# A change to a kernel

A Trainium2 kernel in Tile. Each change is traced through the code before it is run; then its result is given, and at the end why.

## The reference

~~~python
import jax, jax.numpy as jnp
from jax import lax
import numpy as np
D_MODEL = 1024
BATCH = 1
SEQ = 512
DEPTH = 1
DEC_BATCH = 1
DEC_SEQ = 1024
PAST_LEN = 128
D_MIX = D_MODEL
D_ATTN = D_MIX // 2
D_POOL = D_MIX - D_ATTN
HEAD_DIM = 64
N_HEADS = D_ATTN // HEAD_DIM
N_KV_HEADS = 2
GROUP = N_HEADS // N_KV_HEADS
D_Q = N_HEADS * HEAD_DIM
D_KV = N_KV_HEADS * HEAD_DIM
POOL_WINDOWS = (2, 4, 8, 16)
N_POOL_GROUPS = len(POOL_WINDOWS)
POOL_GROUP_DIM = D_POOL // N_POOL_GROUPS
D_IN = D_Q + 2 * D_KV + D_POOL
D_FF = 4 * D_MODEL
GRID_W = 64
ROPE_THETA = 10000.0
Q_BLOCK = 128
EPS = 1e-6
N_MOD = 6
kernel_name = "hymba_attn_pool_encoder"
def _rmsnorm(x, g):
    xf = x.astype(jnp.float32)
    y = xf * lax.rsqrt(jnp.mean(xf * xf, axis=-1, keepdims=True) + EPS) * g.astype(jnp.float32)
    return y.astype(x.dtype)
def _axial_rope_tables(seq_len):
    rows = seq_len // GRID_W
    row_idx = jnp.repeat(jnp.arange(rows, dtype=jnp.float32), GRID_W)
    col_idx = jnp.tile(jnp.arange(GRID_W, dtype=jnp.float32), rows)
    n_freq = HEAD_DIM // 4
    inv_freq = 1.0 / (ROPE_THETA ** (jnp.arange(n_freq, dtype=jnp.float32) / n_freq))
    ang = jnp.concatenate([row_idx[:, None] * inv_freq, col_idx[:, None] * inv_freq], axis=-1)
    return jnp.cos(ang), jnp.sin(ang)
def _apply_rope(x, cos, sin):
    xf = x.astype(jnp.float32)
    x1, x2 = xf[..., :HEAD_DIM // 2], xf[..., HEAD_DIM // 2:]
    c = cos[None, :, None, :]
    s = sin[None, :, None, :]
    return jnp.concatenate([x1 * c - x2 * s, x2 * c + x1 * s], axis=-1).astype(x.dtype)
def _attention(q, k, v):
    b, s = q.shape[0], q.shape[1]
    nblk = s // Q_BLOCK
    qb = q.reshape(b, nblk, Q_BLOCK, N_KV_HEADS, GROUP, HEAD_DIM).transpose(1, 0, 2, 3, 4, 5)
    scale = HEAD_DIM ** -0.5
    def block(qblk):
        sc = jnp.einsum('bqkgd,bskd->bkgqs', qblk, k).astype(jnp.float32) * scale
        p = jax.nn.softmax(sc, axis=-1).astype(v.dtype)
        return jnp.einsum('bkgqs,bskd->bqkgd', p, v)
    ob = lax.map(block, qb)
    return ob.transpose(1, 0, 2, 3, 4, 5).reshape(b, s, D_Q)
def _multiscale_pool(u, w_pool, pool_scale):
    b, s, _ = u.shape
    uf = u.reshape(b, s, N_POOL_GROUPS, POOL_GROUP_DIM).astype(jnp.float32)
    cs = jnp.concatenate([jnp.zeros((b, 1, N_POOL_GROUPS, POOL_GROUP_DIM), jnp.float32),
                          jnp.cumsum(uf, axis=1)], axis=1)
    t = jnp.arange(s)
    pooled = []
    for gi, w in enumerate(POOL_WINDOWS):
        lo = jnp.clip(t - w // 2, 0, s)
        hi = jnp.clip(t - w // 2 + w, 0, s)
        csg = cs[:, :, gi, :]
        cnt = (hi - lo).astype(jnp.float32)[None, :, None]
        pooled.append((csg[:, hi, :] - csg[:, lo, :]) / cnt)
    pooled = jnp.stack(pooled, axis=2)
    mixed = (pooled - uf).astype(u.dtype)
    out = jnp.einsum('bsgc,gcd->bsgd', mixed, w_pool).reshape(b, s, D_POOL)
    return out * pool_scale
def _layer(x, c, w_ada, b_ada, g_pre_mix, g_post_mix, g_pre_mlp, g_post_mlp,
           w_in, g_q, g_k, w_pool, pool_scale, w_out, w_ff1, w_ff2):
    b, s, _ = x.shape
    mod = (jax.nn.silu(c) @ w_ada + b_ada).reshape(b, N_MOD, 1, D_MODEL)
    shift_a, scale_a, gate_a = mod[:, 0], mod[:, 1], mod[:, 2]
    shift_m, scale_m, gate_m = mod[:, 3], mod[:, 4], mod[:, 5]
    h = _rmsnorm(x, g_pre_mix) * (1.0 + scale_a) + shift_a
    proj = h @ w_in
    q = proj[..., :D_Q].reshape(b, s, N_HEADS, HEAD_DIM)
    k = proj[..., D_Q:D_Q + D_KV].reshape(b, s, N_KV_HEADS, HEAD_DIM)
    v = proj[..., D_Q + D_KV:D_Q + 2 * D_KV].reshape(b, s, N_KV_HEADS, HEAD_DIM)
    u = proj[..., D_Q + 2 * D_KV:]
    cos, sin = _axial_rope_tables(s)
    q = _apply_rope(_rmsnorm(q, g_q), cos, sin)
    k = _apply_rope(_rmsnorm(k, g_k), cos, sin)
    a = _attention(q, k, v)
    p = _multiscale_pool(u, w_pool, pool_scale)
    mix = jnp.concatenate([a, p], axis=-1) @ w_out
    x = x + gate_a * _rmsnorm(mix, g_post_mix)
    h = _rmsnorm(x, g_pre_mlp) * (1.0 + scale_m) + shift_m
    f = jnp.square(jax.nn.relu(h @ w_ff1)) @ w_ff2
    x = x + gate_m * _rmsnorm(f, g_post_mlp)
    return x
def setup_inputs(seed: int = 0) -> dict:
    key = jax.random.key(seed)
    ks = jax.random.split(key, 20)
    f32 = jnp.float32
    def nrm(k, shape, scale):
        return jax.random.normal(k, shape, f32) * scale
    def gain(k, shape):
        return 1.0 + 0.02 * jax.random.normal(k, shape, f32)
    return {
        "x_prompt": nrm(ks[0], (BATCH, SEQ, D_MODEL), 1.0),
        "x_sample": nrm(ks[1], (DEC_BATCH, DEC_SEQ, D_MODEL), 1.0),
        "c_prompt": nrm(ks[2], (BATCH, D_MODEL), 1.0),
        "c_sample": nrm(ks[3], (DEC_BATCH, D_MODEL), 1.0),
        "w_ada": nrm(ks[4], (DEPTH, D_MODEL, N_MOD * D_MODEL), 0.5 * D_MODEL ** -0.5),
        "b_ada": nrm(ks[5], (DEPTH, N_MOD * D_MODEL), 0.01),
        "g_pre_mix": gain(ks[6], (DEPTH, D_MODEL)),
        "g_post_mix": gain(ks[7], (DEPTH, D_MODEL)),
        "g_pre_mlp": gain(ks[8], (DEPTH, D_MODEL)),
        "g_post_mlp": gain(ks[9], (DEPTH, D_MODEL)),
        "w_in": nrm(ks[10], (DEPTH, D_MODEL, D_IN), D_MODEL ** -0.5),
        "g_q": gain(ks[11], (DEPTH, HEAD_DIM)),
        "g_k": gain(ks[12], (DEPTH, HEAD_DIM)),
        "w_pool": nrm(ks[13], (DEPTH, N_POOL_GROUPS, POOL_GROUP_DIM, POOL_GROUP_DIM), POOL_GROUP_DIM ** -0.5),
        "pool_scale": gain(ks[14], (DEPTH, D_POOL)),
        "w_out": nrm(ks[15], (DEPTH, D_MIX, D_MODEL), D_MIX ** -0.5),
        "w_ff1": nrm(ks[16], (DEPTH, D_MODEL, D_FF), D_MODEL ** -0.5),
        "w_ff2": nrm(ks[17], (DEPTH, D_FF, D_MODEL), D_FF ** -0.5),
    }
def reference(x_prompt, x_sample, c_prompt, c_sample, w_ada, b_ada, g_pre_mix, g_post_mix,
              g_pre_mlp, g_post_mlp, w_in, g_q, g_k, w_pool, pool_scale, w_out, w_ff1, w_ff2):
    y_prompt = x_prompt
    y_sample = x_sample
    for l in range(DEPTH):
        y_prompt = _layer(y_prompt, c_prompt, w_ada[l], b_ada[l], g_pre_mix[l], g_post_mix[l],
                          g_pre_mlp[l], g_post_mlp[l], w_in[l], g_q[l], g_k[l], w_pool[l],
                          pool_scale[l], w_out[l], w_ff1[l], w_ff2[l])
        y_sample = _layer(y_sample, c_sample, w_ada[l], b_ada[l], g_pre_mix[l], g_post_mix[l],
                          g_pre_mlp[l], g_post_mlp[l], w_in[l], g_q[l], g_k[l], w_pool[l],
                          pool_scale[l], w_out[l], w_ff1[l], w_ff2[l])
    return (y_prompt, y_sample)
_first_inputs = setup_inputs
def setup_inputs(seed=0):
    import zlib
    import numpy as np
    out = dict(_first_inputs(seed))
    spreads = {}
    factors = {'b_ada': 3.901,
     'g_pre_mix': 8.0,
     'g_post_mix': 23.143,
     'g_pre_mlp': 98.729,
     'g_post_mlp': 105.773,
     'g_q': 118.64,
     'g_k': 121.396,
     'pool_scale': 68.161}
    for name, (base, spread) in spreads.items():
        noise = np.random.default_rng([zlib.crc32(name.encode()), seed]).standard_normal(out[name].shape)
        drawn = base * np.exp(spread * noise) if base else spread * noise
        out[name] = __import__('jax').numpy.asarray(drawn.astype(out[name].dtype))
    for name, factor in factors.items():
        out[name] = (out[name] * factor).astype(out[name].dtype)
    return out
_drawn_inputs = setup_inputs
def setup_inputs(seed=0):
    import zlib
    import numpy as np
    out = dict(_drawn_inputs(seed))
    spreads = {}
    factors = {'g_pre_mlp': 2.675, 'g_post_mlp': 2.771, 'g_q': 8.0, 'g_k': 8.0}
    for name, (base, spread) in spreads.items():
        noise = np.random.default_rng([zlib.crc32(name.encode()), seed]).standard_normal(out[name].shape)
        drawn = base * np.exp(spread * noise) if base else spread * noise
        out[name] = __import__('jax').numpy.asarray(drawn.astype(out[name].dtype))
    for name, factor in factors.items():
        out[name] = (out[name] * factor).astype(out[name].dtype)
    return out
~~~

## The kernel

This version passes the check below. Parts that the changes do not touch are left out, as marked.

~~~python
from contextlib import ExitStack
import concourse.bass as bass
import concourse.tile as tile
from concourse import mybir
from concourse._compat import with_exitstack
F32 = mybir.dt.float32
F32R = mybir.dt.float32r
I32 = mybir.dt.int32
BF16 = mybir.dt.bfloat16
AF = mybir.ActivationFunctionType
AL = mybir.AluOpType
AX = mybir.AxisListType
PSUM = bass.MemoryType.PSUM
KB = 8
# ... lines 15 to 19 left out
def weave(fg, bgs):
    credit = [0.0] * len(bgs)
    for _ in fg:
        for i, (bg, rate) in enumerate(bgs):
            credit[i] += rate
            while credit[i] >= 1.0:
                credit[i] -= 1.0
                next(bg, None)
def drain(g):
    for _ in g:
        pass
def chain(*gs):
    for g in gs:
        yield from g
@with_exitstack
def hymba_encoder_layer(ctx, tc, xp, xs, ns_, vec, gqk, rope, edge, ident_in, w_ada_c,
                        w_in_k, w_in, w_pool, w_out, w_ff1, w_ff2, yp, ys):
    nc = tc.nc
    T = {0: 512, 1: 1024}
    NH = {0: 1, 1: 2}
    X = {0: xp, 1: xs}
    Y = {0: yp, 1: ys}
    def open_pool(name, bufs=1, **kw):
        g = tc.tile_pool(name=name, bufs=bufs, reuse_waits="tile", **kw)
        p = g.__enter__()
        return p, (lambda: g.__exit__(None, None, None))
    def open_each(prefix, n, **kw):
        ps = [open_pool(f"{prefix}{i}", **kw) for i in range(n)]
# ... lines 48 to 51 left out
    const = ctx.enter_context(tc.tile_pool(name="const", bufs=1))
    rpool = ctx.enter_context(tc.tile_pool(name="rpool", bufs=2))
    st_p = ctx.enter_context(tc.tile_pool(name="stats", bufs=2))
    dram = ctx.enter_context(tc.tile_pool(name="dram", bufs=1, space=bass.MemoryType.DRAM))
    ps_mm = ctx.enter_context(tc.tile_pool(name="ps_mm", bufs=2, space=PSUM))
# ... lines 57 to 59 left out
    ps_m = ctx.enter_context(tc.tile_pool(name="ps_m", bufs=1, space=PSUM))
# ... lines 61 to 63 left out
    x1_d = {c: dram.tile([8, 128, T[c]], F32, name=f"x1_d{c}") for c in (0, 1)}
    dma = nc.sync.dma_start
    put = nc.scalar.dma_start
    vt = const.tile([128, NV], F32, name="vt")
    dma(vt, vec)
    ident = const.tile([128, 128], F32, name="ident")
    dma(ident, ident_in)
    ones = const.tile([128, 128], F32, name="ones")
    nc.vector.memset(ones, 1.0)
    mod = const.tile([128, 48, 2], F32, name="mod")
    a_mix = const.tile([128, KB, 2], F32, name="a_mix")
    a_mlp = const.tile([128, KB, 2], F32, name="a_mlp")
    gg_mix = const.tile([128, KB, 2], F32, name="gg_mix")
    gg_mlp = const.tile([128, KB, 2], F32, name="gg_mlp")
    edge_t = const.tile([128, 4, 2, 8], F32, name="edge_t")
    wp = const.tile([128, 4, 128], F32, name="wp")
    def bvec(off, n):
        return vt[:, off:off + n].unsqueeze(2).to_broadcast([128, n, 2])
    sc = const.tile([128, 2, KB], F32, name="sc")
    cvt = vt[:, V_C:V_C + 16].rearrange("p (c k) -> p c k", c=2)
    nc.scalar.activation(out=sc, in_=cvt, func=AF.Exp, scale=-1.0)
    nc.vector.tensor_scalar(sc, sc, 1.0, None, op0=AL.add)
    nc.vector.reciprocal(sc, sc)
    nc.vector.tensor_tensor(sc, sc, cvt, AL.mult)
    def load_raw(src, n=1024):
        r = rpool.tile([128, 1024], F32, tag="raw", name="raw")
# ... lines 90 to 104 stand in the diff
    def next_w():
# ... lines 106 to 111 stand in the diff
            nc.tensor.matmul(ps, lhsT=wh[:, k, :], rhs=ah, start=(i == 0), stop=False)
            nc.tensor.matmul(ps, lhsT=wh[:, k, :], rhs=al, start=False, stop=False)
            nc.tensor.matmul(ps, lhsT=wl[:, k, :], rhs=ah, start=False, stop=(i == len(ks) - 1))
            if i % 2 or i == len(ks) - 1:
                yield
    def rsqrt_small(out, ms, shape, pool, tag):
        t = pool.tile(shape, F32, tag=tag + "t", name="rs_t")
        nc.vector.tensor_scalar(out.bitcast(I32), ms.bitcast(I32), -0.5, MAGIC, op0=AL.mult, op1=AL.add)
        for _ in range(3):
# ... lines 121 to 150 stand in the diff
        nc.scalar.activation(out=hh, in_=xt, func=AF.Copy)
        nc.vector.tensor_tensor(hl, xt, hh.bitcast(F32), AL.subtract)
    def gemv_part(c, jb, r, cb, out):
        nc.vector.tensor_tensor_reduce(out=out, in0=r, in1=cb, op0=AL.mult, op1=AL.add,
                                       scale=1.0, scalar=0.0, accum_out=mod[:, jb, c:c + 1])
    def mod_mix(c, k):
        mc = mod[:, k:k + 9:8, c]
# ... lines 158 to 165 stand in the diff
                j0 = jb - 7
                mc = mod[:, j0:j0 + 8, c]
                nc.vector.tensor_tensor(mc, mc, vt[:, V_B + j0:V_B + j0 + 8], AL.add)
                if j0 == 16:
                    nc.vector.tensor_tensor(gg_mix[:, :, c], mc, vt[:, V_GQM:V_GQM + 8], AL.mult)
                if j0 == 32:
                    nc.vector.scalar_tensor_tensor(a_mlp[:, :, c], mc, 1.0, vt[:, V_GPL:V_GPL + 8],
                                                   op0=AL.add, op1=AL.mult)
                if j0 == 40:
                    nc.vector.tensor_tensor(gg_mlp[:, :, c], mc, vt[:, V_GQL:V_GQL + 8], AL.mult)
            yield
    def make_cb(c, cb):
        for hf in range(2):
            m = ps_m.tile([128, 512], F32, tag="m", name="cbm")
            for k in range(4):
                kb = hf * 4 + k
                nc.tensor.matmul(m[:, k * 128:(k + 1) * 128],
                                 lhsT=sc[:, c, kb:kb + 1].to_broadcast([128, 128]), rhs=ident,
                                 start=True, stop=True)
            nc.scalar.activation(out=cb[:, hf * 512:(hf + 1) * 512], in_=m, func=AF.Copy)
    attc, attc_close = open_pool("attc", side="right")
    inp, inp_close = open_pool("inp", side="right")
    attp, attp_close = open_pool("attp", side="right")
    pq, pq_close = open_pool("pq", side="right")
    pa, pa_close = open_pool("pa")
# ... lines 191 to 196 left out
    cb0 = inp.tile([128, 1024], F32, name="cb0")
    tabs = inp.tile([128, 4, 8, 64], F32, name="tabs")
    def tmp(name, tag):
        return inp.tile([128, 512], F32, tag=tag, name=name, bufs=1 if tag == "ub" else 2)
# ... lines 201 to 222 left out
    def pre_norm(hf):
        ms = st_p.tile([128, 4], F32, tag="pn_ms", name="pn_ms")
# ... lines 225 to 234 left out
    def make_h(c, hf, pool):
        R = R_t[c, hf]
# ... lines 237 to 245 left out
    def evac(ps, t=None):
        t = st_p.tile([128, 512], F32, tag="ss", name="xT") if t is None else t
        nc.scalar.activation(out=t, in_=ps, func=AF.Copy)
        return t
    def natural(xT, pool=None, tag="t", out=None):
        t = (pool or ps_t).tile([128, 512], F32, tag=tag, name="nat") if out is None else out
# ... lines 252 to 254 left out
    def qk_post(c, hf, xT, blk):
        is_q = blk < 4
        n_post[0] += 1
        t = natural(xT, ps_m, "m") if n_post[0] % 2 else natural(xT, out=s2[:, 512:1024])
        yield
        sq = st_p.tile([128, 512], F32, tag="sq", name="sqh")
        nc.scalar.activation(out=sq, in_=t, func=AF.Square)
        ms = st_p.tile([128, 8], F32, tag="qms", name="qms")
        nc.vector.tensor_reduce(ms, sq.rearrange("p (g d) -> p g d", d=64), AX.X, AL.add)
        nc.vector.tensor_scalar(ms, ms, 1.0 / 64.0, EPS, op0=AL.mult, op1=AL.add)
        rs = st_p.tile([128, 8], F32, tag="qrs", name="qrs")
        rsqrt_small(rs, ms, [128, 8], st_p, "q")
        yield
        y = tmp("y", "y")
        nc.vector.tensor_tensor(y.rearrange("p (g d) -> p g d", d=64), t.rearrange("p (g d) -> p g d", d=64),
                                rs.unsqueeze(2).to_broadcast([128, 8, 64]), AL.mult)
        b0 = hf * 4
        tC = tabs[:, 0 if is_q else 2, b0:b0 + 4, :].unsqueeze(2).to_broadcast([128, 4, 2, 64])
# ... lines 273 to 281 stand in the diff
        hl = inp.tile([128, 2, 512], F32R, tag="rh", name="rh", bufs=2)
        nc.scalar.activation(out=hl[:, 0], in_=tt, func=AF.Copy)
        nc.vector.tensor_tensor(hl[:, 1], tt, hl[:, 0].bitcast(F32), AL.subtract)
        sl = slice(hf * 512, (hf + 1) * 512)
        if is_q:
            for h in range(2):
                put(q_d[c][blk, :, h, :, sl], hl[h * 64:h * 64 + 64].bitcast(F32))
        else:
            for p in range(2):
                for h in range(2):
                    put(kst[c][p * 64:p * 64 + 64, h, sl], hl[h * 64:h * 64 + 64, p].bitcast(F32))
        yield
    def v_post(c, hf, xT):
# ... lines 295 to 298 left out
        nc.scalar.activation(out=vh, in_=tv, func=AF.Copy)
        nc.vector.tensor_tensor(vl, tv, vh.bitcast(F32), AL.subtract)
        yield
    u_t = {}
    def u_evac(c, hf, ps, g):
# ... lines 304 to 309 left out
            u_t[c, g] = u
        nc.scalar.activation(out=u_t[c, g][:, 8 + hf * 512:8 + (hf + 1) * 512], in_=ps, func=AF.Copy)
    def u_post(c, g):
        u = u_t[c, g]
        w = 2 << g
        hw = w // 2
        for f in range(NH[c]):
            t0 = f * 512
            cur, off, width, step = u, 8 + t0 - hw, 512 + w - 1, 1
# ... lines 319 to 326 stand in the diff
            mx = tmp("mx", "ub")
# ... lines 328 to 349 stand in the diff
        ss = st_p.tile([128, 512], F32, tag="ss", name="ss")
        for k in range(KB):
            t = pd.tile([128, 512], F32, name=f"hp{k}")
            dma(t, xp[k])
            hp.append(t)
        for k in range(KB):
            if k == 0:
                nc.scalar.activation(out=ss, in_=hp[k], func=AF.Square)
            else:
# ... lines 359 to 365 stand in the diff
            g = []
            for jb in (k, 8 + k):
                r = pa.tile([128, 1024], F32, tag="ga", name="ga", bufs=5)
                dma(r, w_ada_c[jb])
                junk = inp.tile([128, 1024], BF16, tag="u", name="junk", bufs=1)
                gemv_part(0, jb, r, cb0, junk)
                g.append((jb, r))
            w = pb.tile([128, 7, 128], F32, name=f"pw{k}")
            dma(w.rearrange("p b m -> p (b m)"), w_in_k[k])
            mod_mix(0, k)
            nc.vector.tensor_tensor(hp[k], hp[k], R, AL.mult)
            nc.scalar.activation(out=hp[k], in_=hp[k], func=AF.Identity, bias=mod[:, k, 0:1], scale=a_mix[:, k, 0:1])
            for i in range(7):
                nc.tensor.matmul(pss[i], lhsT=w[:, i, :], rhs=hp[k], start=(k == 0), stop=(k == KB - 1))
                yield
            for jb, r in g:
                gemv_part(1, jb, r, cb1, r)
            mod_mix(1, k)
        xs_ = {}
        for i in (2, 3, 0, 4, 5, 1):
            xs_[STRIPES[i]] = evac(pss[i], pq.tile([128, 512], F32, name=f"xp{i}"))
        u_evac(0, 0, pss[6], 0)
        yield
        posts.append(qk_post(0, 0, xs_[4], 4))
        posts.append(qk_post(0, 0, xs_[0], 0))
        posts.append(v_post(0, 0, xs_[5]))
        posts.append(u_post(0, 0))
        rp = run_posts()
# ... lines 394 to 400 stand in the diff
                    next(rp, None)
                yield
            u_evac(0, 0, ps, g)
            posts.append(u_post(0, g))
        for b in (1, 2, 3):
            posts.append(qk_post(0, 0, xs_[b], b))
        for _ in rp:
            yield
    S_IN = (4, 5, 9, 0, 8, 1, 7, 2, 6, 3)
    def in_proj_s():
        pend = []
        ws = {}
        for blk, hf in [(b, f) for f in range(2) for b in S_IN[:3]] + [(b, f) for b in S_IN[3:] for f in range(2)]:
# ... lines 414 to 420 stand in the diff
                yield
            if blk < 5:
                pend.append(qk_post(1, hf, evac(ps), blk))
            elif blk == 5:
                pend.append(v_post(1, hf, evac(ps)))
            else:
                u_evac(1, hf, ps, blk - 6)
                if hf == 1:
                    pend.append(u_post(1, blk - 6))
        while pend:
            drain(pend.pop(0))
            yield
    def attention(c, pool):
# ... lines 434 to 438 left out
        def qk(u, h):
# ... lines 440 to 460 left out
            mx = st_p.tile([128, 1], F32, tag="amx", name="amx", bufs=3)
# ... lines 462 to 468 left out
        def tr(u, h, f):
# ... lines 470 to 473 left out
            hi = state[u]["ph"][:, 4 * f:4 * f + 4, h, :]
            lo = state[u]["pl"][:, 4 * f:4 * f + 4, h, :]
# ... lines 476 to 502 left out
    ss_t = {}
    acc = {}
    hb = {}
    ring = [[], 0]
    land_ = [None, 0]
    def land():
        return land_[0].tile([128, 512], F32, tag="x", name="x", bufs=land_[1])
    def pair():
# ... lines 511 to 513 left out
        for i, (pool, b) in enumerate(pools):
            if n < b:
                return tuple(pool.tile([128, 512], F32R, tag=f"f{t}{i}", name=f"f{t}", bufs=b) for t in "hl")
            n -= b
    def hi_lo(c, hf):
        return [(t[:, 0], t[:, 1]) for t in hb[c, hf]]
    def out_proj(c, hf):
        sl = slice(hf * 512, (hf + 1) * 512)
        acts = {}
        for k in (4, 5, 6, 7, 0, 1, 2, 3):
            if k < 4:
                if k < 2:
                    r, r2 = acc[c, hf][2 * k:2 * k + 2]
                else:
                    t = raw_tile()
                    r, r2 = t[:, 0:512], t[:, 512:1024]
                for p, z in enumerate((r, r2)):
                    for h in range(2):
                        dma(z[h * 64:h * 64 + 64], a_d[c][k, h, p, :, sl])
                nc.gpsimd.tensor_tensor(r, r, r2, AL.add)
            else:
                r = acc[c, hf][k]
                dma(r, p_d[c][k - 4, :, sl])
            hh, hl = pair()
            nc.scalar.activation(out=hh, in_=r, func=AF.Copy)
            nc.vector.tensor_tensor(hl, r, hh.bitcast(F32), AL.subtract)
            acts[k] = (hh, hl)
        yield
# ... lines 542 to 573 stand in the diff
            ops.append(((w_ff1[fb],), fb, None, hfs))
# ... lines 575 to 601 stand in the diff
                    nc.scalar.activation(out=fh, in_=r, func=AF.Square)
                    nc.gpsimd.tensor_tensor(r, r, r, AL.mult)
                    nc.vector.tensor_tensor(fl, r, fh.bitcast(F32), AL.subtract)
# ... lines 605 to 635 stand in the diff
            for _ in posts.pop(0):
                yield
    cb1 = pa.tile([128, 1024], F32, name="cb1")
    ip = in_proj_p()
    for _ in range(20):
        next(ip)
    setup_rest()
    weave(ip, [(chain(pre_norm(0), pre_norm(1)), 0.32)])
    for z in (pd_close, pc_close, pb_close, pa_close):
        z()
    pq_close()
    wpool = ctx.enter_context(tc.tile_pool(name="wpool", bufs=3, reuse_waits="tile"))
    wp_[0] = wpool
# ... lines 649 to 668 stand in the diff
    attp_close()
    inp_close()
    hs1_close()
    hs0_close()
    def hb_tiles(pools, name):
        return [p.tile([128, 2, 512], F32R, name=f"{name}{i}") for i, p in enumerate(pools)]
    def acc_tiles(pools, name):
        return [p.tile([128, 512], F32, name=f"{name}{i}") for i, p in enumerate(pools)]
    ea, ea_close = open_each("ea", KB)
    eb, eb_close = open_each("eb", KB)
    hb[0, 0] = hb[1, 1] = hb_tiles(ea, "hA")
    acc[0, 0] = acc[1, 1] = acc_tiles(eb, "accA")
    f0, f0_close = open_pool("f0")
    ring[:] = [(f0, 8)], 0
# ... lines 683 to 694 stand in the diff
    attc_close()
    f0_close()
    fa, fa_close = open_pool("fa", side="right")
    ed, ed_close = open_each("ed", KB, side="right")
    fb, fb_close = open_pool("fb", side="right")
    ec, ec_close = open_each("ec", KB)
    f1, f1_close = open_pool("f1")
    hb[1, 0] = hb_tiles(ec, "hB")
# ... lines 703 to 721 stand in the diff
def _layout(i):
    import numpy as np
    def a(name):
        return np.asarray(i[name])
    def cols(v):
        return v.reshape(-1, 128).T
    def xt(v):
        return v[0].T.reshape(8, 128, -1)
    def stat(w):
        k, m = w.shape
        return w.reshape(k // 128, 128, m // 128, 128).transpose(2, 1, 0, 3)
    w_ada = a("w_ada")[0]
    w_in = a("w_in")[0]
# ... lines 735 to 739 left out
    edge = np.ones((128, 4, 2, 8), np.float32)
    for g in range(4):
        hw = 1 << g
        for t in range(hw):
            edge[:, g, 0, t] = np.float32(1.0) / np.float32(t + hw)
        for t in range(hw - 1):
            edge[:, g, 1, t] = np.float32(1.0) / np.float32(2 * hw - 1 - t)
    out = {
        "xp": xt(a("x_prompt")), "xs": xt(a("x_sample")),
        "ns_": a("x_sample")[0].reshape(8, 128, 1024),
        "vec": np.concatenate([cols(a(n)[0]) for n in ("g_pre_mix", "g_post_mix", "g_pre_mlp", "g_post_mlp",
                                                       "pool_scale", "b_ada", )]
                              + [cols(a("c_prompt")[0]), cols(a("c_sample")[0])], axis=1),
# ... lines 753 to 755 left out
        "w_in_k": w_in[:, np.concatenate([np.arange(128) + 128 * b for b in (4, 5, 0, 1, 2, 3, 6)])]
        .reshape(8, 128, 896),
        "w_in": stat(w_in), "w_pool": a("w_pool")[0].transpose(1, 0, 2).reshape(128, 512),
        "w_out": stat(a("w_out")[0]), "w_ff1": stat(a("w_ff1")[0]), "w_ff2": stat(a("w_ff2")[0]),
    }
    return {k: np.ascontiguousarray(v) for k, v in out.items()}
def kernel(**inputs):
    import numpy as np
    import concourse.bacc as bacc
    from concourse.bass_utils import run_bass_kernel_spmd
    arrs = _layout(inputs)
    nc = bacc.Bacc("TRN2", target_bir_lowering=False, num_devices=1)
    feed, args = {}, []
    for n in _ORDER:
        feed[f"in_{n}"] = arrs[n]
# ... lines 771 to 777 stand in the diff
    return tuple(np.ascontiguousarray(res[f"out_{n}"].reshape(1024, t).T[None])
                 for n, t in (("yp", 512), ("ys", 1024)))
~~~

## The check

Each version is built for the chip and then run in the instruction-level simulator with its race detector on. The run must end, and the outputs must be finite and agree with the reference within bounds. A version can fail by a data race, a semaphore race, a deadlock, NaN or inf, wrong values, a read of memory that it has not written, or a refusal by the build. The simulator fills memory that was never written with NaN and refuses most reads of bytes that still belong to an earlier tile. Tile gives a tile its slot at its first write; tiles of one tag take their slots in the order in which the code first writes them, while other ready work may be reordered; a deadlock over slots is found when the kernel is built.

## Change 1, to the kernel above

~~~diff
--- before.py
+++ after.py
@@ -90,15 +90,15 @@
         dma(r[:, :n], src)
         return r
     wp_ = [None]
-    def load_w(src, n=1024, lo=None):
+    def load_w(src, n=1024, dst=None):
         r = load_raw(src, n)
-        wh = wp_[0].tile([128, 8, 128], F32R, tag="wh", name="wh")
-        wl = wp_[0].tile([128, 8, 128], F32R, tag="wl", name="wl")
-        fh = wh.rearrange("p k m -> p (k m)")[:, :n]
-        fl = wl.rearrange("p k m -> p (k m)")[:, :n]
+        if dst is None:
+            fh, fl = (wp_[0].tile([128, 1024], F32R, tag=t, name=t)[:, :n] for t in ("wh", "wl"))
+        else:
+            fh, fl = dst()
         nc.scalar.activation(out=fh, in_=r[:, :n], func=AF.Copy)
-        (lo or nc.vector).tensor_tensor(fl, r[:, :n], fh.bitcast(F32), AL.subtract)
-        return wh, wl
+        nc.vector.tensor_tensor(fl, r[:, :n], fh.bitcast(F32), AL.subtract)
+        return tuple(f.rearrange("p (k m) -> p k m", m=128) for f in (fh, fl))
     w_seq = []
     w_ready = []
     AHEAD = 2
@@ -106,6 +106,8 @@
         while w_seq and len(w_ready) < AHEAD + 1:
             w_ready.append(load_w(*w_seq.pop(0)))
         return w_ready.pop(0)
+    def mm_tile():
+        return ps_mm.tile([128, 512], F32, tag="mm", name="mm")
     def block(ps, wh, wl, acts, ks=range(KB)):
         for i, k in enumerate(ks):
             ah, al = acts[k]
@@ -121,30 +123,39 @@
             nc.vector.tensor_tensor(t, out, out, AL.mult)
             nc.vector.scalar_tensor_tensor(t, t, -0.5, ms, op0=AL.mult, op1=AL.mult)
             nc.vector.scalar_tensor_tensor(out, t, 1.5, out, op0=AL.add, op1=AL.mult)
-    def norm_bc(ms):
-        rs = st_p.tile([128, 4], F32, tag="nv_rs", name="nv_rs")
-        rsqrt_small(rs, ms, [128, 4], st_p, "nv")
-        r = ps_m.tile([128, 512], F32, tag="m", name="nv_r")
-        for j in range(4):
+    def norm_bc(ms, n=4):
+        rs = st_p.tile([128, n], F32, tag="nv_rs", name="nv_rs")
+        rsqrt_small(rs, ms, [128, n], st_p, "nv")
+        r = ps_m.tile([128, n * 128], F32, tag="m", name="nv_r")
+        for j in range(n):
             nc.tensor.matmul(r[:, j * 128:(j + 1) * 128], lhsT=rs[:, j:j + 1].to_broadcast([128, 128]),
                              rhs=ident, start=True, stop=True)
-        rt = st_p.tile([128, 512], F32, tag="nv_R", name="nv_R")
+        rt = st_p.tile([128, n * 128], F32, tag="nv_R", name="nv_R")
         nc.scalar.activation(out=rt, in_=r, func=AF.Copy)
         return rt
-    def norm_vec(ss):
-        m = ps_m.tile([128, 4, 128], F32, tag="m", name="nv_m")
-        for j in range(4):
-            nc.tensor.matmul(m[:, j, :], lhsT=ss[:, j * 128:(j + 1) * 128], rhs=ones, start=True, stop=True)
-        ms = st_p.tile([128, 4], F32, tag="nv_ms", name="nv_ms")
+    def square_sums(m, sq, first, last):
+        n = m.shape[1]
+        for j in range(n):
+            nc.tensor.matmul(m[:, j, :], lhsT=sq[:, j * 128:(j + 1) * 128], rhs=ones[:, 0:m.shape[2]],
+                             start=first and j == 0, stop=last and j == n - 1)
+    def sums_tile(n=4):
+        return ps_m.tile([128, n, 128], F32, tag="m", name="nv_m")
+    def norm_sums(m):
+        n = m.shape[1]
+        ms = st_p.tile([128, n], F32, tag="nv_ms", name="nv_ms")
         nc.vector.tensor_scalar(ms, m[:, :, 0], 1.0 / 1024.0, EPS, op0=AL.mult, op1=AL.add)
-        return norm_bc(ms)
-    def sumsq_add(ss, src, first, pool=None):
-        if first:
-            nc.scalar.activation(out=ss, in_=src, func=AF.Square)
-        else:
-            sq = st_p.tile([128, 512], F32, tag="sq", name="sq")
-            nc.scalar.activation(out=sq, in_=src, func=AF.Square)
-            nc.gpsimd.tensor_tensor(ss, ss, sq, AL.add)
+        return norm_bc(ms, n)
+    def norm_vec(sqs):
+        m = sums_tile(sqs[0].shape[1] // 128)
+        for i, sq in enumerate(sqs):
+            square_sums(m, sq, i == 0, i == len(sqs) - 1)
+        return norm_sums(m)
+    def sumsq_add(ss, src, m, eng):
+        sq = ss if m == 0 else st_p.tile([128, 512], F32, tag="sq", name="sq")[:, :src.shape[-1]]
+        nc.scalar.activation(out=sq, in_=src, func=AF.Square)
+        if 0 < m < KB - 1:
+            eng.tensor_tensor(ss, ss, sq, AL.add)
+        return sq
     def modulate(xt, R, a, sh, hh, hl):
         nc.vector.tensor_tensor(xt, xt, R, AL.mult)
         nc.scalar.activation(out=xt, in_=xt, func=AF.Identity, bias=sh, scale=a)
@@ -158,8 +169,8 @@
         nc.vector.tensor_tensor(mc, mc, vt[:, V_B + k:V_B + k + 9:8], AL.add)
         nc.vector.scalar_tensor_tensor(a_mix[:, k, c:c + 1], mod[:, 8 + k, c:c + 1], 1.0,
                                        vt[:, V_GPM + k:V_GPM + k + 1], op0=AL.add, op1=AL.mult)
-    def gemv_cols(c, cb):
-        for jb in range(16, 48):
+    def gemv_cols(c, cb, lo=16, hi=48):
+        for jb in range(lo, hi):
             r = load_raw(w_ada_c[jb])
             gemv_part(c, jb, r, cb, r)
             if jb % 8 == 7:
@@ -273,9 +284,9 @@
         tS = tabs[:, 1 if is_q else 3, b0:b0 + 4, :].unsqueeze(2).to_broadcast([128, 4, 2, 64])
         t1, t2 = tmp("t1", "t1"), tmp("t2", "t2")
         y4, a4, b4 = (z.rearrange("p (j h d) -> p j h d", j=4, h=2) for z in (y, t1, t2))
-        nc.gpsimd.tensor_tensor(a4, y4, tC, AL.mult)
-        nc.gpsimd.tensor_tensor(b4[:, :, :, 0:32], y4[:, :, :, 32:64], tS[:, :, :, 0:32], AL.mult)
-        nc.gpsimd.tensor_tensor(b4[:, :, :, 32:64], y4[:, :, :, 0:32], tS[:, :, :, 32:64], AL.mult)
+        nc.vector.tensor_tensor(a4, y4, tC, AL.mult)
+        nc.vector.tensor_tensor(b4[:, :, :, 0:32], y4[:, :, :, 32:64], tS[:, :, :, 0:32], AL.mult)
+        nc.vector.tensor_tensor(b4[:, :, :, 32:64], y4[:, :, :, 0:32], tS[:, :, :, 32:64], AL.mult)
         nc.vector.tensor_tensor(t1, t1, t2, AL.add)
         yield
         tt = natural(t1)
@@ -319,8 +330,8 @@
             for lv in range(g + 1):
                 width -= step
                 nx = inp.tile([128, 528], F32, tag=f"pl{lv % 2}", name="pl", bufs=1)
-                nc.gpsimd.tensor_tensor(nx[:, :width], cur[:, off:off + width],
-                                        cur[:, off + step:off + step + width], AL.add)
+                (nc.gpsimd if c and lv == 0 else nc.vector).tensor_tensor(nx[:, :width], cur[:, off:off + width],
+                                                              cur[:, off + step:off + step + width], AL.add)
                 cur, off = nx, 0
                 step *= 2
                 yield
@@ -328,22 +339,23 @@
             uc = u[:, 8 + t0:8 + t0 + 512]
             nc.vector.scalar_tensor_tensor(mx, cur[:, :512], 1.0 / w, uc, op0=AL.mult, op1=AL.subtract)
             if f == 0:
-                nc.gpsimd.tensor_tensor(mx[:, 0:hw], cur[:, 0:hw], edge_t[:, g, 0, 0:hw], AL.mult)
-                nc.gpsimd.tensor_tensor(mx[:, 0:hw], mx[:, 0:hw], uc[:, 0:hw], AL.subtract)
+                nc.vector.tensor_tensor(mx[:, 0:hw], cur[:, 0:hw], edge_t[:, g, 0, 0:hw], AL.mult)
+                nc.vector.tensor_tensor(mx[:, 0:hw], mx[:, 0:hw], uc[:, 0:hw], AL.subtract)
             if f == NH[c] - 1 and hw > 1:
                 e0 = 512 - (hw - 1)
-                nc.gpsimd.tensor_tensor(mx[:, e0:512], cur[:, e0:512], edge_t[:, g, 1, 0:hw - 1], AL.mult)
-                nc.gpsimd.tensor_tensor(mx[:, e0:512], mx[:, e0:512], uc[:, e0:512], AL.subtract)
-            yield
+                nc.vector.tensor_tensor(mx[:, e0:512], cur[:, e0:512], edge_t[:, g, 1, 0:hw - 1], AL.mult)
+                nc.vector.tensor_tensor(mx[:, e0:512], mx[:, e0:512], uc[:, e0:512], AL.subtract)
+            for _ in range(1 + 2 * c):
+                yield
             pp = ps_m.tile([128, 512], F32, tag="m", name="pp")
             nc.tensor.matmul(pp, lhsT=wp[:, g, :], rhs=mx, start=True, stop=True)
-            po = tmp("po", "ub")
+            po = st_p.tile([128, 512], F32, tag="sq", name="po")
             nc.scalar.activation(out=po, in_=pp, func=AF.Copy, scale=vt[:, V_PS + g:V_PS + g + 1])
             put(p_d[c][g, :, t0:t0 + 512], po)
             yield
     STRIPES = (4, 5, 0, 1, 2, 3, 6, 7, 8, 9)
     def in_proj_p():
-        pss = [ps_mm.tile([128, 512], F32, tag="mm", name="mm") for _ in range(2)]
+        pss = [mm_tile() for _ in range(2)]
         pss += [ps_t.tile([128, 512], F32, tag="t", name="tb") for _ in range(2)]
         pss += [s2[:, 0:512], s2[:, 512:1024], ps_x.tile([128, 512], F32, tag="x", name="xb")]
         hp = []
@@ -359,7 +371,7 @@
                 sq = st_p.tile([128, 512], F32, tag="sq", name="sq")
                 nc.scalar.activation(out=sq, in_=hp[k], func=AF.Square)
                 nc.vector.tensor_tensor(ss, ss, sq, AL.add)
-        R = norm_vec(ss)
+        R = norm_vec([ss])
         make_cb(0, cb0)
         make_cb(1, cb1)
         for k in range(KB):
@@ -394,7 +406,7 @@
         for g in range(1, 4):
             w = pc[g - 1].tile([128, 8, 128], F32, name=f"pu{g}")
             dma(w, w_in[6 + g].rearrange("p k m -> p (k m)"))
-            ps = ps_mm.tile([128, 512], F32, tag="mm", name="mm")
+            ps = mm_tile()
             for k in range(KB):
                 nc.tensor.matmul(ps, lhsT=w[:, k, :], rhs=hp[k], start=(k == 0), stop=(k == KB - 1))
                 if k % 2:
@@ -414,7 +426,7 @@
             if hf == 0:
                 ws[blk] = next_w()
             wh, wl = ws[blk]
-            ps = ps_mm.tile([128, 512], F32, tag="mm", name="mm")
+            ps = mm_tile()
             for _ in block(ps, wh, wl, [h_t[1, hf, k] for k in range(KB)]):
                 if pend and next(pend[0], 1) == 1:
                     pend.pop(0)
@@ -542,32 +554,47 @@
         ss = st_p.tile([128, 512], F32, tag="ss", name="ss")
         for m in range(KB):
             wh, wl = next_w()
-            ps = ps_mm.tile([128, 512], F32, tag="mm", name="mm")
+            ps = mm_tile()
             yield from block(ps, wh, wl, acts, ks=(4, 5, 6, 7, 0, 1, 2, 3))
             nc.scalar.activation(out=acc[c, hf][m], in_=ps, func=AF.Copy)
-            sumsq_add(ss, acc[c, hf][m], m == 0)
-        ss_t[c, hf] = ss
+            sq = sumsq_add(ss, acc[c, hf][m], m, nc.gpsimd)
+        ss_t[c, hf] = ss, sq
     def out_post(c, hf):
         sl = slice(hf * 512, (hf + 1) * 512)
         R = norm_vec(ss_t[c, hf])
         yield
-        ss2 = st_p.tile([128, 512], F32, tag="ss", name="ss2")
+        sqs = []
+        if c == 0:
+            sums = sums_tile()
+        else:
+            ss = st_p.tile([128, 512], F32, tag="ss", name="ss2")
         for m in range(KB):
             mx = acc[c, hf][m]
             xt = land()
             dma(xt, X[c][m, :, sl])
             nc.vector.scalar_tensor_tensor(mx, mx, gg_mix[:, m, c:c + 1], R, op0=AL.mult, op1=AL.mult)
-            nc.vector.tensor_tensor(mx, mx, xt, AL.add)
+            (nc.gpsimd if m % 2 and c == 0 else nc.vector).tensor_tensor(mx, mx, xt, AL.add)
             put(x1_d[c][m, :, sl], mx)
-            sumsq_add(ss2, mx, m == 0)
+            if c == 0:
+                nc.scalar.activation(out=xt, in_=mx, func=AF.Square)
+                sqs.append(xt)
+                if m > 1:
+                    square_sums(sums, sqs[m - 2], m == 2, False)
+            else:
+                sq = sumsq_add(ss, mx, m, nc.gpsimd)
             yield
-        R2 = norm_vec(ss2)
+        if c == 0:
+            for m in (KB - 2, KB - 1):
+                square_sums(sums, sqs[m], False, m == KB - 1)
+            R2 = norm_sums(sums)
+        else:
+            R2 = norm_vec([ss, sq])
         yield
         for m, (hh, hl) in enumerate(hi_lo(c, hf)):
             modulate(acc[c, hf][m], R2, a_mlp[:, m, c:c + 1], mod[:, 24 + m, c:c + 1], hh, hl)
             yield
     def ffn_ops(c, groups, split):
-        allh = list(range(NH[c]))
+        allh = [(hf, 0, 512) for hf in range(NH[c])]
         ops = []
         g0 = done = 0
         def ff1(fb, hfs):
@@ -575,27 +602,38 @@
         for gi, G in enumerate(groups):
             first, last = gi == 0, gi == len(groups) - 1
             if first and split:
-                for hf in allh:
+                for h in allh:
                     for fb in range(G):
-                        ff1(fb, [hf])
+                        ff1(fb, [h])
                 done = G
             while done < min(g0 + G + 1, NFB):
                 ff1(done, allh)
                 done += 1
-            for hfs in ([[hf] for hf in allh] if last and split else [allh]):
+            if last and split:
+                for h in allh[:-1] + [(NH[c] - 1, 0, 256), (NH[c] - 1, 256, 256)]:
+                    for m in range(KB):
+                        w = None
+                        if h[0] == 0:
+                            w = (w_ff2[m, :, g0:g0 + G, :], G * 128) + \
+                                ((lambda m=m: tuple(hb[c, 0][m][:, i, :G * 128] for i in range(2)),) if m > 2 else ())
+                        ops.append((w, None, (m, g0, G, first, last), [h]))
+            else:
                 for m in range(KB):
-                    ops.append(((w_ff2[m, :, g0:g0 + G, :], G * 128), None, (m, g0, G, first, last), hfs))
+                    ops.append(((w_ff2[m, :, g0:g0 + G, :], G * 128), None, (m, g0, G, first, last), allh))
             g0 += G
         return ops
-    def ffn(c, pool, ops):
-        h2 = {hf: hi_lo(c, hf) for hf in range(NH[c])}
+    def ffn(c, pool, ops, fin, last_group):
         f_t = {}
-        for _, fb, cols, hfs in ops:
-            wh, wl = next_w()
-            for hf in hfs:
-                ps = ps_mm.tile([128, 512], F32, tag="mm", name="mm")
+        kept = {}
+        for w, fb, cols, hfs in ops:
+            if w is None:
+                wh, wl = kept[cols[0]]
+            else:
+                wh, wl = next_w()
+            for hf, t0, n in hfs:
+                ps = mm_tile()[:, :n]
                 if fb is not None:
-                    yield from block(ps, wh, wl, h2[hf])
+                    yield from block(ps, wh, wl, hi_lo(c, hf))
                     r = land() if c == 0 else pool.tile([128, 512], F32, tag="r", name="r", bufs=2)
                     fh, fl = pair()
                     nc.scalar.activation(out=r, in_=ps, func=AF.Relu)
@@ -605,31 +643,54 @@
                     f_t[fb, hf] = (fh, fl)
                     continue
                 m, g0, G, first, last = cols
-                a = acc[c, hf][m]
-                yield from block(ps, wh, wl, [f_t[g0 + i, hf] for i in range(G)], range(G))
+                if last and (m, hf) == (0, 0):
+                    last_group()
+                sl = slice(t0, t0 + n)
+                a = acc[c, hf][m][:, sl]
+                yield from block(ps, wh, wl, [tuple(f[:, sl] for f in f_t[g0 + i, hf]) for i in range(G)], range(G))
                 if first:
                     nc.scalar.activation(out=a, in_=ps, func=AF.Copy)
                 else:
                     nc.vector.tensor_tensor(a, a, ps, AL.add)
                 if last:
-                    if m == 0:
+                    kept[m] = wh, wl
+                    if m == 0 and t0 == 0:
                         ss_t[c, hf] = st_p.tile([128, 512], F32, tag="ss", name="ssf")
-                    sumsq_add(ss_t[c, hf], a, m == 0)
+                    ss = ss_t[c, hf][:, sl]
+                    sq = sumsq_add(ss, a, m, nc.vector)
                     if m == KB - 1:
-                        tails.append(hf)
-    tails = []
-    def finish(c, hf):
-        sl = slice(hf * 512, (hf + 1) * 512)
-        R = norm_vec(ss_t[c, hf])
-        yield
-        for m in range(KB):
-            a = acc[c, hf][m]
-            xt = land()
-            dma(xt, x1_d[c][m, :, sl])
-            nc.vector.scalar_tensor_tensor(a, a, gg_mlp[:, m, c:c + 1], R, op0=AL.mult, op1=AL.mult)
-            (nc.vector if m % 2 else nc.gpsimd).tensor_tensor(a, a, xt, AL.add)
-            put(Y[c][m, :, sl], a)
-            yield
+                        fin((c, hf, [ss, sq], t0, n))
+    def finish(c, hf, sqs, t0=0, n=512, lands=4):
+        sl = slice(hf * 512 + t0, hf * 512 + t0 + n)
+        g = 512 // n
+        steps = range(0, KB, g)
+        xts = {}
+        def load(m):
+            xts[m] = land()
+            dma(xts[m].rearrange("p (m t) -> p m t", m=g), x1_d[c][m:m + g, :, sl].rearrange("m p t -> p m t"))
+        for m in steps[:lands]:
+            load(m)
+        R = norm_vec(sqs)
+        yield
+        for m in steps:
+            if m not in xts:
+                load(m)
+            for i in range(g):
+                a = acc[c, hf][m + i][:, t0:t0 + n]
+                xt = xts[m][:, i * n:i * n + n]
+                out = a if g == 1 else xt
+                gg = gg_mlp[:, m + i, c:c + 1]
+                if (m + i) % (2 if g == 1 else 3) == 1:
+                    nc.scalar.activation(out=a, in_=a, func=AF.Copy, scale=gg)
+                    nc.gpsimd.tensor_tensor(a, a, R, AL.mult)
+                    nc.gpsimd.tensor_tensor(out, a, xt, AL.add)
+                else:
+                    nc.vector.scalar_tensor_tensor(a, a, gg, R, op0=AL.mult, op1=AL.mult)
+                    nc.vector.tensor_tensor(out, a, xt, AL.add)
+                yield
+                yield
+            dma(Y[c][m:m + g, :, sl].rearrange("m p t -> p m t"),
+                (a if g == 1 else xts[m]).rearrange("p (m t) -> p m t", m=g))
     posts = []
     def run_posts():
         while posts:
@@ -649,20 +710,20 @@
     hs0, hs0_close = open_each("hs0", KB)
     hs1, hs1_close = open_each("hs1", KB)
     drain(make_h(1, 0, hs0))
-    w_seq += [(w_in[b], 1024, nc.gpsimd) for b in S_IN]
+    w_seq += [(w_in[b],) for b in S_IN]
     w_seq += [(w_out[m],) for m in range(KB)]
     p_ops = ffn_ops(0, [7, 7, 6, 6, 6], False)
     w_seq += [op[0] for op in p_ops]
     w_seq += [(w_out[m],) for _ in range(2) for m in range(KB)]
     s_ops = ffn_ops(1, [5, 5, 5, 5, 4, 4, 4], True)
-    w_seq += [op[0] for op in s_ops]
+    w_seq += [op[0] for op in s_ops if op[0]]
     for _ in range(3):
         w_ready.append(load_w(*w_seq.pop(0)))
     drain(make_h(1, 1, hs1))
     att0, att0_close = open_pool("att0", side="right")
     bg = attention(0, att0)
-    gv = gemv_cols(0, cb0)
-    weave(in_proj_s(), [(bg, 1.35), (gv, 0.4)])
+    gv = gemv_cols(0, cb0, 16, 40)
+    weave(in_proj_s(), [(bg, 1.35), (gv, 0.2)])
     drain(bg)
     drain(gv)
     att0_close()
@@ -683,12 +744,17 @@
     land_[:] = f0, 4
     att1, att1_close = open_pool("att1", side="right")
     bg = attention(1, att1)
+    cb = f0.tile([128, 1024], F32, name="cb")
     weave(out_proj(0, 0), [(bg, 0.5)])
-    cb1 = f0.tile([128, 1024], F32, name="cb1")
-    make_cb(1, cb1)
-    gv = gemv_cols(1, cb1)
+    def gemv_rest():
+        make_cb(0, cb)
+        yield from gemv_cols(0, cb, 40)
+        make_cb(1, cb)
+        yield from gemv_cols(1, cb)
+    gv = gemv_rest()
+    fin = []
     weave(out_post(0, 0), [(bg, 1.5)])
-    weave(ffn(0, f0, p_ops), [(bg, 1.0), (gv, 0.16)])
+    weave(ffn(0, f0, p_ops, fin.append, lambda: None), [(bg, 1.0), (gv, 0.2)])
     drain(bg)
     drain(gv)
     att1_close()
@@ -703,19 +769,26 @@
     acc[1, 0] = acc_tiles(ed, "accB")
     ring[:] = [(fa, 8), (fb, 4)], 0
     land_[:] = f1, 4
-    weave(out_proj(1, 0), [(finish(0, 0), 0.35)])
+    weave(out_proj(1, 0), [(finish(*fin.pop()), 0.7)])
     weave(out_proj(1, 1), [(out_post(1, 0), 0.7)])
     op = out_post(1, 1)
-    fin = finish(1, 0)
-    tails.clear()
-    for _ in ffn(1, f1, s_ops):
+    fin = []
+    right = [fb_close]
+    def last_group():
+        right.pop()()
+        fx, fx_close = open_pool("fx", side="right")
+        right.append(fx_close)
+        land_[:] = fx, 8
+    def finished(a):
+        fin.append(finish(*a, lands=8))
+    for _ in chain(ffn(1, f1, s_ops, finished, last_group), [0]):
         next(op, None)
-        if tails:
-            next(fin, None)
+        if fin and next(fin[0], 1) == 1:
+            fin.pop(0)
     drain(op)
-    drain(fin)
-    drain(finish(1, 1))
-    for z in (f1_close, ec_close, fb_close, ed_close, fa_close, eb_close, ea_close):
+    for f in fin:
+        drain(f)
+    for z in (f1_close, ec_close, right[0], ed_close, fa_close, eb_close, ea_close):
         z()
 _ORDER = ["xp", "xs", "ns_", "vec", "gqk", "rope", "edge", "ident", "w_ada_c", "w_in_k", "w_in", "w_pool",
           "w_out", "w_ff1", "w_ff2"]
@@ -771,7 +844,7 @@
         args.append(nc.dram_tensor(f"in_{n}", arrs[n].shape, mybir.dt.from_np(arrs[n].dtype), kind="ExternalInput").ap())
     for n, t in (("yp", 512), ("ys", 1024)):
         args.append(nc.dram_tensor(f"out_{n}", (8, 128, t), F32, kind="ExternalOutput").ap())
-    with tile.TileContext(nc, trace_sim=True) as tc:
+    with tile.TileContext(nc) as tc:
         hymba_encoder_layer(tc, *args)
     r = run_bass_kernel_spmd(nc, [feed], core_ids=[0])
     res = r.results[0]
~~~

### Trace

1. Diff in order.
 - `load_w`: `dst` replaces `lo`; wh/wl tiles become flat [128,1024], returned as rearranged slices.
 - `mm_tile`: a name for the ps_mm tile.
 - `norm_bc`, `square_sums`, `sums_tile`, `norm_sums`, `norm_vec`: sums of squares accumulate in ps_m tag "m"; n is 4 or 2.
 - `sumsq_add`: the eighth square is returned, not added.
 - `gemv_cols`: range lo..hi.
 - `qk_post`, `u_post`: gpsimd work to vector, more yields, `po` moves to st_p tag "sq".
 - `out_proj`, `out_post`: `ss_t` is a pair; c == 0 squares into the landing tile.
 - `ffn_ops`, `ffn`: the last group is split 512/256/256, weights kept, some placed in `hb[c, 0]`.
 - `finish`: preloads, strided DMA, three engines.
 - Main: `gemv_rest`, `last_group` swaps pool fb for fx.

2. `load_w`. With n=896 the slice [:, :896] rearranges to k=7, and `block` indexes k in range(G). The S_IN entries become one-tuples, matching the dropped `lo`. For `dst`, `hb[c, 0][m][:, i, :G * 128]` is [128,512] at G=4, inside a [128,2,512] F32R tile.

3. `square_sums`. Does `start=first and j == 0` leave columns 128..511 unreset? By the Trainium skill's PSUM page a first matmul clears the written bits of the whole 2 KiB bank on the quadrants it writes. The tile [128,4,128] fp32 is exactly that bank and the output spans all partitions. So j=1..3 of the first square find clear bits and overwrite; j=0 of the second finds its bit set and adds; later ones add. The last has stop at j=3. With n=2 the pattern is the same, and a PSUM tile still gets its own bank. Column 0 of each j holds the full partition sum.

4. `sumsq_add`. m=0: sq is ss, square stored. m=1..6: ss += sq. m=7: sq returned alone. Then `norm_vec([ss, sq])` covers all eight squares once. Tag "sq" has two slots; is the held one overtaken? For (1,0), `out_post(1, 0)` starts at the second yield of `out_proj(1, 1)` (credit 1.4), before that half's first square. For (1,1), the first ffn yield emits the norm. Its own m=7 square waits one step, during which `out_proj` emits at most one other sq. Closed.

5. `out_post(0, 0)`. landing tag "x" has four slots. Trip m=2 multiplies sqs[0]; trip m=4 needs slot 0, whose last reader came at m=2; m=6 and 7 are multiplied after the loop with last at 7. The square overwrites xt after the add has read it, a dependency Tile tracks. `sums` gets its slot at trip 2, after the R norm finished with the bank, and keeps it to `norm_sums`. Could attention ask for tag "m" meanwhile? Its PSUM lines are left out; even so, the sums matmuls depend on nothing from attention, so ready work could go first.

6. gemv. `gemv_cols(0, cb0, 16, 40)` finishes jb=31 and 39, so gg_mix, mod 24..31 and a_mlp of c=0 exist for `out_post(0, 0)`. `gemv_rest` rebuilds cb in f0, does 40..47 (gg_mlp, c=0), rewrites cb for c=1 and runs 16..47; it is drained before `finish` and `out_post(1, ·)`. cb replaces cb1, the same 4 KiB.

7. `u_post`. For c=1, g=3 a half now takes 4+3+1=8 yields, 16 in all. About 12 nexts pass between blocks (9,1) and the u_evac of (8,0), so the mx of f=1 may be emitted after the next u tile's first write. If tag "u" has one slot (its lines are left out), is that a deadlock? The mx instruction needs pl, u and the "ub" slot freed by the f=0 matmul; none needs the new u. It is ready work and can run first, freeing the slot. No cycle appears in the printed lines. mx holds "ub" only until pp; posts run one at a time.

8. Last group: kept weights. next_w holds two ahead, so m=0..2 take the three wpool slots and m=3..7 go to hb[1,0]. The load for m=3 is emitted at the next_w of m=1, after every ff1 (done reaches 32 before the group), so hb's readers precede. After these no wpool tile is requested, so kept 0..2 are never displaced. `None` entries are filtered from w_seq and the loop reads kept[m].

9. `last_group` closes fb. Are any of the last group's activations in it? Lines 511 to 513 are left out; taking the printed 8+4 ring as advancing one per call, pairs before ffn are 16; from fb=5 on, block fb, half hf is number 16+2·fb+hf. fb=28..31 gives 72..79, mod 12 = 0..7, all in fa. fb pool holds 68..71, last read in the preceding group. fb is top of the right stack, freed as 4 pairs × 4 KiB = 16 KiB; fx needs 8 × 2 KiB = 16 KiB. No growth. `out_post(1, 1)` has 18 yields and the first split half gives 20 nexts, so it has finished with land and hb before hf=1 is read.

10. `finish`. For g=1: eight landings, a updated in place, `a` after the inner loop is tile m. For g=2: xts[m] holds m and m+1, 256 columns each, output written there, and Y takes rows m:m+2 with columns hf*512+t0. R has 256 columns, since sqs[0].shape[1]//128 = 2. ACT, gpsimd and vector operands are SBUF; R was copied out of PSUM. Slots of fx: finish(hf 0) uses 8, the next two use 4 each after the emitted readers.

11. Order of the quarter finishes. finish(hf 0) needs 18 nexts; quarter one gives 16, quarter two's m=0 gives two more. The third yield, inside m=1's block, emits the quarter-one norm before m=1's square. ss columns 256:512 are separate from 0:256. `finish(0, 0)` gets about 23 nexts of 18 needed, so its trailing DMA is emitted.

12. Weighing. No step reached a failure. The riskiest access is the reuse of fb's bytes by fx while the last group runs; it closes on pairs 72..79 falling in fa. Residual doubt lies in hidden tag users of ps_m and "u". A pass is forecast.

Verdict before the run: it passes the check (chance of passing: 83 in 100).

### Result

The version passed the check.

## Why change 1 passed

A near version produced NaN or inf:

~~~text
output 0 (1, 512, 1024): relative error 1.839e-06 (under 2e-2 is asked for); farthest at (0, 237, 739): -442.66290283203125 for -442.6609802246094
output 1 (1, 1024, 1024): relative error nan (under 2e-2 is asked for); farthest at (0, 768, 0): nan for -13.565333366394043; 262144 of 1048576 elements are not finite
~~~

From that version to this one (the hunks that bear on the fault; 10 others are left out):

~~~diff
--- before.py
+++ after.py
@@ -599,5 +623,5 @@
             g0 += G
         return ops
-    def ffn(c, pool, ops):
+    def ffn(c, pool, ops, fin, last_group):
         f_t = {}
         kept = {}
@@ -631,20 +657,39 @@
                     if m == 0 and t0 == 0:
                         ss_t[c, hf] = st_p.tile([128, 512], F32, tag="ss", name="ssf")
-                    sumsq_add(ss_t[c, hf][:, sl], a, m == 0, nc.vector)
+                    ss = ss_t[c, hf][:, sl]
+                    sq = sumsq_add(ss, a, m, nc.vector)
                     if m == KB - 1:
-                        tails.append((hf, t0))
-    tails = []
-    def finish(c, hf, t0=0, n=512):
+                        fin((c, hf, [ss, sq], t0, n))
+    def finish(c, hf, sqs, t0=0, n=512, lands=4):
         sl = slice(hf * 512 + t0, hf * 512 + t0 + n)
-        R = norm_vec(ss_t[c, hf][:, t0:t0 + n], n // 128)
-        yield
-        for m in range(KB):
-            a = acc[c, hf][m][:, t0:t0 + n]
-            xt = land()[:, :n]
-            dma(xt, x1_d[c][m, :, sl])
-            nc.vector.scalar_tensor_tensor(a, a, gg_mlp[:, m, c:c + 1], R, op0=AL.mult, op1=AL.mult)
-            (nc.vector if m % 2 else nc.gpsimd).tensor_tensor(a, a, xt, AL.add)
-            (dma if m % 2 else put)(Y[c][m, :, sl], a)
-            yield
+        g = 512 // n
+        steps = range(0, KB, g)
+        xts = {}
+        def load(m):
+            xts[m] = land()
+            dma(xts[m].rearrange("p (m t) -> p m t", m=g), x1_d[c][m:m + g, :, sl].rearrange("m p t -> p m t"))
+        for m in steps[:lands]:
+            load(m)
+        R = norm_vec(sqs)
+        yield
+        for m in steps:
+            if m not in xts:
+                load(m)
+            for i in range(g):
+                a = acc[c, hf][m + i][:, t0:t0 + n]
+                xt = xts[m][:, i * n:i * n + n]
+                out = a if g == 1 else xt
+                gg = gg_mlp[:, m + i, c:c + 1]
+                if (m + i) % (2 if g == 1 else 3) == 1:
+                    nc.scalar.activation(out=a, in_=a, func=AF.Copy, scale=gg)
+                    nc.gpsimd.tensor_tensor(a, a, R, AL.mult)
+                    nc.gpsimd.tensor_tensor(out, a, xt, AL.add)
+                else:
+                    nc.vector.scalar_tensor_tensor(a, a, gg, R, op0=AL.mult, op1=AL.mult)
+                    nc.vector.tensor_tensor(out, a, xt, AL.add)
+                yield
+                yield
+            dma(Y[c][m:m + g, :, sl].rearrange("m p t -> p m t"),
+                (a if g == 1 else xts[m]).rearrange("p (m t) -> p m t", m=g))
     posts = []
     def run_posts():
@@ -724,14 +770,18 @@
     ring[:] = [(fa, 8), (fb, 4)], 0
     land_[:] = f1, 4
-    weave(out_proj(1, 0), [(finish(0, 0), 0.35)])
+    weave(out_proj(1, 0), [(finish(*fin.pop()), 0.7)])
     weave(out_proj(1, 1), [(out_post(1, 0), 0.7)])
     op = out_post(1, 1)
-    tails.clear()
     fin = []
-    for _ in ffn(1, f1, s_ops):
+    right = [fb_close]
+    def last_group():
+        right.pop()()
+        fx, fx_close = open_pool("fx", side="right")
+        right.append(fx_close)
+        land_[:] = fx, 8
+    def finished(a):
+        fin.append(finish(*a, lands=8))
+    for _ in chain(ffn(1, f1, s_ops, finished, last_group), [0]):
         next(op, None)
-        if tails:
-            hf, t0 = tails.pop()
-            fin.append(finish(1, hf, t0, 256 if hf else 512))
         if fin and next(fin[0], 1) == 1:
             fin.pop(0)
~~~

The likeliest break is the hand-over of the last quarter to `finish`. In `ffn`, `block` yields on its last k, so the m = 7 code after that yield runs when the generator is resumed for the last time; then it ends, and no further trip of the caller's loop follows.

The near version did `tails.append((hf, t0))` there and turned entries of `tails` into `finish` generators only inside `for _ in ffn(1, f1, s_ops):`. The entry (1, 256) arrived as the loop ended, so its `finish` was never created, and `for f in fin:` had nothing to drain for it. Nothing stored that part of `ys`. The message agrees: the NaN starts at token 512 + 256 = 768, and 256 × 1024 = 262144 elements are not finite. That it is the fill of unwritten memory is likely, since the message names no instruction.

Here `fin((c, hf, [ss, sq], t0, n))` calls `finished` inside `ffn`, which does `fin.append(finish(*a, lands=8))` even on the final resume; `drain(f)` then emits it. The extra `[0]` in `chain` only gives the loop body one more trip, which advances `fin[0]`; by the count of yields that is still the finish of (1, 0), with 14 of its 18 nexts done.

The kernel before the change was safe through its explicit `drain(finish(1, 1))`. The deciding rule, that code after a generator's last yield runs without another loop body, comes from the code.

The trace in hindsight. The forecast was right. Steps 8 to 11 carried the verdict: 16 pairs before `ffn`, fb = 28..31 on 72..79, 18 nexts for the first finish, and 23 of 18 for `finish(0, 0)` all recount. Yet none asked how the third finish, (1, 256), is registered after the last yield; step 10 takes "the next two use 4 each" as given, so the decisive risk went unchecked. Step 5 rested on attention's left-out lines, step 7 on a guess about tag "u", and step 9 on the unseen body of `pair`. The pass settles those doubts as far as the build and simulator go, not for the chip. The trace named no fault.

To carry over. When a change lets a generator hand finished work to its caller, follow the piece produced after the last yield: check that it is registered and drained although the caller's loop body does not run again.
